# Attention scores: masking moved from a PE mask matmul to a fused DVE add-and-reduce, with in-place exponentials and the transposed-probability copies moved to ACT

A Trainium2 kernel in raw Bass, reviewed for correctness before it was run.

## The reference

~~~python
import jax, jax.numpy as jnp
from jax import lax
import numpy as np
D_MODEL = 1024
BATCH = 1
SEQ = 512
DEPTH = 2
N_A_LAYERS = DEPTH // 2
N_B_LAYERS = DEPTH - N_A_LAYERS
D_FF = 2816
RMS_EPS = 1e-6
RWKV_HEAD_DIM = 64
RWKV_HEADS = D_MODEL // RWKV_HEAD_DIM
D_DECAY_LORA = 64
D_AAA_LORA = 64
D_MV_LORA = 32
D_GATE_LORA = 64
GN_EPS = 64e-5
DIL_GROUPS = ((128, 1), (512, 4), (2048, 16))
N_GROUPS = len(DIL_GROUPS)
ATTN_HEAD_DIM = 64
ATTN_HEADS = D_MODEL // ATTN_HEAD_DIM
Q_WIDTH = N_GROUPS * ATTN_HEADS * ATTN_HEAD_DIM
NEG_INF = -1e30
kernel_name = "rwkv7_yoco_dilated_macaron"
def rms_norm(x, g):
    xf = x.astype(jnp.float32)
    y = xf * lax.rsqrt(jnp.mean(xf * xf, axis=-1, keepdims=True) + RMS_EPS)
    return (y * g.astype(jnp.float32)).astype(x.dtype)
def swiglu(h, w_in, w_out):
    gate, up = jnp.split(h @ w_in, 2, axis=-1)
    return (jax.nn.silu(gate) * up) @ w_out
def token_shift(x):
    return jnp.pad(x, ((0, 0), (1, 0), (0, 0)))[:, :-1]
def rwkv7_recurrence(r, decay, k, v, a, b):
    Bsz, T, H, N = r.shape
    def step(S, inp):
        r_t, w_t, k_t, v_t, a_t, b_t = inp
        sa = jnp.einsum('bhij,bhj->bhi', S, a_t)
        S = S * w_t[:, :, None, :] + sa[..., None] * b_t[:, :, None, :] + v_t[..., None] * k_t[:, :, None, :]
        y = jnp.einsum('bhij,bhj->bhi', S, r_t)
        return S, y
    xs = tuple(jnp.moveaxis(t.astype(jnp.float32), 1, 0) for t in (r, decay, k, v, a, b))
    S0 = jnp.zeros((Bsz, H, N, N), jnp.float32)
    _, ys = lax.scan(step, S0, xs)
    return jnp.moveaxis(ys, 0, 1)
def rwkv7_time_mix(h, v_first, vres, mu, w_rkv, w0, w1, w2, a0, a1, a2, g1, g2,
                   k_k, k_a, r_k, ln_w, ln_b, w_o):
    Bsz, T, C = h.shape
    heads = lambda t: t.reshape(Bsz, T, RWKV_HEADS, RWKV_HEAD_DIM)
    xx = token_shift(h) - h
    xr, xw, xk, xv, xa, xg = [h + xx * mu[j] for j in range(6)]
    r = xr @ w_rkv[0]
    k = xk @ w_rkv[1]
    v = xv @ w_rkv[2]
    w = -jax.nn.softplus(-(w0 + jnp.tanh(xw @ w1) @ w2)) - 0.5
    decay = jnp.exp(-jnp.exp(w.astype(jnp.float32)))
    if vres is None:
        v_first = v
    else:
        v0, v1, v2 = vres
        v = v + (v_first - v) * jax.nn.sigmoid(v0 + (xv @ v1) @ v2)
    a = jax.nn.sigmoid(a0 + (xa @ a1) @ a2)
    g = jax.nn.sigmoid(xg @ g1) @ g2
    kk = heads(k * k_k).astype(jnp.float32)
    kk = kk / jnp.maximum(jnp.linalg.norm(kk, axis=-1, keepdims=True), 1e-12)
    k = k * (1.0 + (a - 1.0) * k_a)
    rh, kh, vh = heads(r), heads(k), heads(v)
    y = rwkv7_recurrence(rh, heads(decay), kh, vh, -kk, kk * heads(a))
    mean = jnp.mean(y, axis=-1, keepdims=True)
    var = jnp.mean(jnp.square(y - mean), axis=-1, keepdims=True)
    y = ((y - mean) * lax.rsqrt(var + GN_EPS)).reshape(Bsz, T, C) * ln_w + ln_b
    bonus = jnp.sum(rh * kh * r_k, axis=-1, keepdims=True) * vh
    y = y.astype(h.dtype) + bonus.reshape(Bsz, T, C)
    return (y * g) @ w_o, v_first
def dilated_group_attention(q, k, v, window, dilation):
    Bsz, T, H, Dh = q.shape
    blk = window // dilation
    Tp = -(-T // window) * window
    M = Tp // dilation
    NB = M // blk
    def to_blocks(t):
        t = jnp.pad(t, ((0, 0), (0, Tp - T), (0, 0), (0, 0)))
        t = t.reshape(Bsz, M, dilation, H, Dh).transpose(0, 2, 1, 3, 4)
        return t.reshape(Bsz, dilation, NB, blk, H, Dh)
    def with_prev(t):
        prev = jnp.pad(t, ((0, 0), (0, 0), (1, 0), (0, 0), (0, 0), (0, 0)))[:, :, :-1]
        return jnp.concatenate([prev, t], axis=3)
    def from_blocks(t):
        t = t.reshape((Bsz, dilation, M) + t.shape[4:])
        t = jnp.swapaxes(t, 1, 2).reshape((Bsz, Tp) + t.shape[3:])
        return t[:, :T]
    qb, kb, vb = to_blocks(q), to_blocks(k), to_blocks(v)
    ks, vs = with_prev(kb), with_prev(vb)
    s = jnp.einsum('brnqhd,brnkhd->brnhqk', qb, ks).astype(jnp.float32)
    qi = jnp.arange(blk)[:, None]
    kj = jnp.arange(2 * blk)[None, :]
    band = (kj >= qi) & (kj <= qi + blk)
    mask = band[None] & ((jnp.arange(NB)[:, None, None] > 0) | (kj >= blk)[None])
    s = jnp.where(mask[None, None, :, None], s, NEG_INF)
    m = jnp.max(s, axis=-1, keepdims=True)
    p = jnp.exp(s - m)
    l = jnp.sum(p, axis=-1, keepdims=True)
    o = jnp.einsum('brnhqk,brnkhd->brnqhd', p / l, vs.astype(jnp.float32))
    lse = jnp.swapaxes((m + jnp.log(l))[..., 0], -1, -2)
    return from_blocks(o), from_blocks(lse)
def shared_kv(x, kv_norm, w_kv, k_gain):
    Bsz, T, _ = x.shape
    kv = (rms_norm(x, kv_norm) @ w_kv).reshape(Bsz, T, 2, N_GROUPS, ATTN_HEADS, ATTN_HEAD_DIM)
    k = rms_norm(kv[:, :, 0], k_gain[:, None, :])
    return k, kv[:, :, 1]
def dilated_attention_mixer(h, k_sh, v_sh, w_q, q_gain, w_o):
    Bsz, T, _ = h.shape
    q = (h @ w_q).reshape(Bsz, T, N_GROUPS, ATTN_HEADS, ATTN_HEAD_DIM)
    q = rms_norm(q, q_gain[:, None, :]) * ATTN_HEAD_DIM ** -0.5
    outs, lses = [], []
    for g, (win, dil) in enumerate(DIL_GROUPS):
        o, lse = dilated_group_attention(q[:, :, g], k_sh[:, :, g], v_sh[:, :, g], win, dil)
        outs.append(o)
        lses.append(lse)
    alpha = jax.nn.softmax(jnp.stack(lses, axis=0), axis=0)
    o = jnp.sum(alpha[..., None] * jnp.stack(outs, axis=0), axis=0)
    return o.reshape(Bsz, T, ATTN_HEADS * ATTN_HEAD_DIM).astype(h.dtype) @ w_o
def setup_inputs(seed: int = 0) -> dict:
    key = jax.random.key(seed)
    ks = iter(jax.random.split(key, 40))
    f32 = jnp.float32
    D, F, NA, NB = D_MODEL, D_FF, N_A_LAYERS, N_B_LAYERS
    H, N = RWKV_HEADS, RWKV_HEAD_DIM
    def nrm(shape, scale):
        return jax.random.normal(next(ks), shape, f32) * scale
    def gain(shape):
        return 1.0 + nrm(shape, 0.02)
    def unif(shape, lo, hi):
        return jax.random.uniform(next(ks), shape, f32, lo, hi)
    return {
        "x": nrm((BATCH, SEQ, D), 1.0),
        "ffn_norm": gain((DEPTH, 2, D)),
        "ffn_w_in": nrm((DEPTH, 2, D, 2 * F), D ** -0.5),
        "ffn_w_out": nrm((DEPTH, 2, F, D), F ** -0.5),
        "mix_norm": gain((DEPTH, D)),
        "rwkv_mu": unif((NA, 6, D), 0.0, 1.0),
        "rwkv_w_rkv": nrm((NA, 3, D, D), D ** -0.5),
        "rwkv_w0": unif((NA, D), -5.0, -1.0),
        "rwkv_w1": nrm((NA, D, D_DECAY_LORA), D ** -0.5),
        "rwkv_w2": nrm((NA, D_DECAY_LORA, D), 0.1 * D_DECAY_LORA ** -0.5),
        "rwkv_a0": nrm((NA, D), 0.1),
        "rwkv_a1": nrm((NA, D, D_AAA_LORA), D ** -0.5),
        "rwkv_a2": nrm((NA, D_AAA_LORA, D), 0.5 * D_AAA_LORA ** -0.5),
        "rwkv_v0": 1.0 + nrm((NA - 1, D), 0.1),
        "rwkv_v1": nrm((NA - 1, D, D_MV_LORA), D ** -0.5),
        "rwkv_v2": nrm((NA - 1, D_MV_LORA, D), 0.5 * D_MV_LORA ** -0.5),
        "rwkv_g1": nrm((NA, D, D_GATE_LORA), D ** -0.5),
        "rwkv_g2": nrm((NA, D_GATE_LORA, D), D_GATE_LORA ** -0.5),
        "rwkv_k_k": 0.85 + nrm((NA, D), 0.05),
        "rwkv_k_a": 1.0 + nrm((NA, D), 0.05),
        "rwkv_r_k": nrm((NA, H, N), 0.1),
        "rwkv_ln_w": gain((NA, D)),
        "rwkv_ln_b": nrm((NA, D), 0.02),
        "rwkv_w_o": nrm((NA, D, D), D ** -0.5),
        "kv_norm": gain((D,)),
        "w_kv": nrm((D, 2 * Q_WIDTH), D ** -0.5),
        "k_norm": gain((N_GROUPS, ATTN_HEAD_DIM)),
        "attn_w_q": nrm((NB, D, Q_WIDTH), D ** -0.5),
        "q_norm": gain((NB, N_GROUPS, ATTN_HEAD_DIM)),
        "attn_w_o": nrm((NB, ATTN_HEADS * ATTN_HEAD_DIM, D), (ATTN_HEADS * ATTN_HEAD_DIM) ** -0.5),
    }
def reference(x, ffn_norm, ffn_w_in, ffn_w_out, mix_norm, rwkv_mu, rwkv_w_rkv, rwkv_w0,
              rwkv_w1, rwkv_w2, rwkv_a0, rwkv_a1, rwkv_a2, rwkv_v0, rwkv_v1, rwkv_v2,
              rwkv_g1, rwkv_g2, rwkv_k_k, rwkv_k_a, rwkv_r_k, rwkv_ln_w, rwkv_ln_b, rwkv_w_o,
              kv_norm, w_kv, k_norm, attn_w_q, q_norm, attn_w_o):
    v_first = None
    k_sh = None
    v_sh = None
    for l in range(DEPTH):
        x = x + 0.5 * swiglu(rms_norm(x, ffn_norm[l, 0]), ffn_w_in[l, 0], ffn_w_out[l, 0])
        h = rms_norm(x, mix_norm[l])
        if l < N_A_LAYERS:
            vres = None if l == 0 else (rwkv_v0[l - 1], rwkv_v1[l - 1], rwkv_v2[l - 1])
            y, v_first = rwkv7_time_mix(h, v_first, vres, rwkv_mu[l], rwkv_w_rkv[l], rwkv_w0[l],
                                        rwkv_w1[l], rwkv_w2[l], rwkv_a0[l], rwkv_a1[l], rwkv_a2[l],
                                        rwkv_g1[l], rwkv_g2[l], rwkv_k_k[l], rwkv_k_a[l], rwkv_r_k[l],
                                        rwkv_ln_w[l], rwkv_ln_b[l], rwkv_w_o[l])
        else:
            i = l - N_A_LAYERS
            y = dilated_attention_mixer(h, k_sh, v_sh, attn_w_q[i], q_norm[i], attn_w_o[i])
        x = x + y
        x = x + 0.5 * swiglu(rms_norm(x, ffn_norm[l, 1]), ffn_w_in[l, 1], ffn_w_out[l, 1])
        if l == N_A_LAYERS - 1:
            k_sh, v_sh = shared_kv(x, kv_norm, w_kv, k_norm)
    return x
_drawn_inputs = setup_inputs
def setup_inputs(seed=0):
    import zlib
    import numpy as np
    out = dict(_drawn_inputs(seed))
    spreads = {}
    factors = {'ffn_norm': 3.323,
     'mix_norm': 2.884,
     'rwkv_w1': 8.0,
     'rwkv_w2': 8.0,
     'rwkv_k_k': 3.06,
     'rwkv_ln_w': 5.329,
     'rwkv_ln_b': 5.223,
     'kv_norm': 8.0,
     'k_norm': 8.0,
     'q_norm': 8.0}
    for name, (base, spread) in spreads.items():
        noise = np.random.default_rng([zlib.crc32(name.encode()), seed]).standard_normal(out[name].shape)
        drawn = base * np.exp(spread * noise) if base else spread * noise
        out[name] = __import__('jax').numpy.asarray(drawn.astype(out[name].dtype))
    for name, factor in factors.items():
        out[name] = (out[name] * factor).astype(out[name].dtype)
    return out
~~~

## The kernel before

This version passed the check below.

Parts that the change does not touch are left out, as marked.

~~~python
from contextlib import ExitStack
import numpy as np
import concourse.bass as bass
from concourse import mybir
F32 = mybir.dt.float32
F32R = mybir.dt.float32r
ALU = mybir.AluOpType
ACT = mybir.ActivationFunctionType
AX = mybir.AxisListType
BF16 = mybir.dt.bfloat16
NEG = -1e30
P = 128
SLOTS = 4
LEAD = SLOTS - 1
CHUNK = 1024
KV_PHASE = 3
LEVELS = 6
ORDER = """
    ktok-1.0 btok-1.0 ynorm-2.0 tu+0.0 s-1.0 flip+0.0 gs+0.3 inv-1.0 state-1.3 kp+2.0 z-1.1 kka+1.0
    zs-2.1 decay-2.1 xs+0.3 bkb+2.0 lift+0.1 tw+0.0 zwza+1.0 ta+0.0 uscan+1.0 join+0.1 dec+0.0 zs-2.2
    decay-2.2 state-1.4 gs+0.4 uscan+1.1 s-1.1 kkp+1.0 lift+0.2 z-1.2 inv-1.1 flip+0.1 bkk+2.0 state-1.5
    bsp+0.0 s-1.2 join+0.2 root-3.0 xs+0.4 z-1.3 lift+0.3 bv+0.0 flip+0.2 arr+1.0 s-1.3 state-1.6
# ... lines 23 to 29 left out
EARLY = ("zwza", "tw", "ta", "dec", "undec", "pscan", "uscan", "pend", "tk", "kkp", "kk", "kka", "kp", "ara", "arr",
         "bkb", "bkk", "rk")
SPLIT_AT = ("tw", "dec", "ta", "undec")
WO_TAIL = [(k, m) for k in range(2) for m in (3, 4, 2, 6, 7)] + [(0, 5), (1, 5)] + [(2, m) for m in (3, 4, 2, 6, 7, 5)]
# ... lines 34 to 56 left out
def build(nc, a, out, lo=0, upto=99):
    x_in = a["x"]
    _, T, D = x_in.shape
    KT = D // P
    FF = a["ffn_w_out"].shape[2]
    FT = FF // P
    TB = T // P
    EPS = 1e-6
    GROUPS = FT // 2
    G_CHUNKS = KT // 2
    FFN_CHUNKS = GROUPS * G_CHUNKS + FT
    assert T == 512 and D == 1024 and FT % 2 == 0 and GROUPS % 2 == 1 and (FT - 2) % SLOTS == 0
    ctx = ExitStack()
    with ctx:
        def sb(name, shape, dt=F32):
            return ctx.enter_context(nc.sbuf_tensor(name, shape, dt))
        def sem(name):
            return ctx.enter_context(nc.semaphore(name))
        GN_EPS = 64e-5
        psum = ctx.enter_context(nc.psum_tensor("bank", [P, 8, 512], F32))
        bank = [psum[:, i, :] for i in range(8)]
        def tensors(stack, **shapes):
            return [stack.enter_context(nc.sbuf_tensor(n, [P, *sh], dt)) for n, (sh, dt) in shapes.items()]
        CH, HD = 64, 64
        NC, UNITS = T // CH, 2 * TB
        K_SQ_AT = 3 * KT * P + 32 + KT * (T + 1) + 12 * T
# ... lines 83 to 98 left out
        HT, KP = T // 2, KT // 2
# ... lines 100 to 136 left out
        NG = a["k_norm"].shape[0]
        HEADS = D // HD
        with ExitStack() as c:
# ... lines 140 to 142 left out
                values, probs, probs_t = tensors(
                    c2, values=((2, NG, TB, P), F32), probs=((2, 2, 2, 2 * P), F32), probs_t=((2, 2, 4, P), F32))
            with ExitStack() as c3:
                (spread_w,) = tensors(c3, spread_w=((2, 2, TB, 2, HD), F32))
            _, q_all = tensors(c, xg_again=((2 * KT, T), F32), q_all=((KT, NG, T), F32))
            with ExitStack() as c4:
                stage, raw, raw_sq, group_stat = tensors(
                    c4, stage=((2, 4, T), F32), raw=((TB, T), F32), raw_sq=((2, T), F32), group_stat=((4, 8 * TB), F32))
            with ExitStack() as c5:
                (keys,) = tensors(c5, keys=((2, NG, T), F32))
            with ExitStack() as c6:
                (o_hl,) = tensors(c6, o_hl=((KT, 2, T), F32R))
            (_, masks_f, masks_bf, ident_bf, select, onehot, penalty, sums, picked, turned, joint) = tensors(
                c, o_again=((KT, 2, T), F32), masks_f=((3, P), F32), masks_bf=((4, T), BF16), ident_bf=((P,), BF16),
                select=((TB, P), F32), onehot=((TB,), F32), penalty=((TB,), F32),
                sums=((2, TB, 2, HEADS), F32), picked=((TB, 2 * HEADS, TB), F32), turned=((TB, 2 * HEADS), F32),
                joint=((8, TB, HEADS), F32))
        k_dram = nc.dram_tensor("k_dram", (NG, KT, P, T), F32, kind="Internal").ap()
        v_dram = nc.dram_tensor("v_dram", (NG, TB, P, D), F32, kind="Internal").ap()
        PAR = {}
        vectors = []
        for l in range(2):
            for s in range(2):
                vectors.append((f"ffn{l}{s}", a["ffn_norm"][l, s]))
        for l in range(2):
            vectors.append((f"mix{l}", a["mix_norm"][l]))
# ... lines 169 to 179 left out
        ROWS_A = P // KT
        def col(name, k):
            return par[:, PAR[name] + k:PAR[name] + k + 1]
        PAR_QK = len(vectors) * KT
        PAR_LOADS = [(PAR["ffn00"], 4, a["ffn_norm"].rearrange("l s d -> (l s d)")),
# ... lines 185 to 187 left out
        PAR_EXT = PAR_QK + 2 * NG
# ... lines 189 to 205 left out
        EVENTS = dict(
# ... lines 207 to 210 left out
        S = {name: sem(f"rwkv_{name}") for name in EVENTS}
# ... lines 212 to 327 left out
        def update_dve(dve, ph):
# ... lines 329 to 371 left out
            for i in range(first, KT):
# ... lines 373 to 376 left out
                if ph["ssq"] is not None:
                    add_squares(i)
        def update_act(act, ph, first=0, end=KT):
            u, p, st = ph["x"], ph["prep"], ph["stat"]
            for i in range(first, end):
# ... lines 382 to 385 left out
                if p is not None:
                    act.activation(xg_hi[:, m], x[:, m], ACT.Copy, scale=col(ph["gain"], m)).then_inc(xg_hi_ready, 1)
                if st is not None:
                    if KT * ph["ssq"] + i >= 2:
# ... lines 390 to 403 left out
        def spread_squares_pe(pe, ph):
            pe.wait_ge(ssq_ready, KT * (ph["ssq"] + 1))
            pe.wait_ge(x_new, KT * (ph["x"] + 1))
            if ph["cols"] is not None:
                pe.wait_ge(var_ready, ph["cols"] + 1)
            pe.matmul(bank[7][:, :], ones[:, :], ssq[:, :], start=True, stop=True).then_inc(squares_spread, 1)
        def rstd_dve(dve, ph):
            n = ph["rstd"]
# ... lines 412 to 443 left out
        IN_ORDER = tuple(range(KT))
        PLAIN = 3
        TILES = FT - 2 * PLAIN
        WT_CHUNKS = 2 * TILES
        AHEAD = 6
        NORMED_STEPS = KT + 4
# ... lines 450 to 530 left out
        def normed_dve(dve, ph):
# ... lines 532 to 543 left out
            dve.tensor_tensor(s4, a12, s2, ALU.subtract).then_inc(sums_step, 1)
        def normed_places(own, summed):
            return [own[:, :, 0, first], summed[:, 0], summed[:, 1], own[:, :, 1, first], own[:, :, 0, second],
                    summed[:, 2], own[:, :, 1, second]]
# ... lines 548 to 562 left out
        def hid_high(act, ph, k, i=None):
            base, c1 = ph["nth"] * FT, out_start(ph)
            act.wait_ge(hid_done, base + min(k + AHEAD + 1, FT) if k < AHEAD else base + FT)
            if k >= 2:
                act.wait_ge(w_used, plus(c1 + max(k - SLOTS + 1, 0) if k >= AHEAD else c1, i, SLOTS))
            act.activation(hid_slot(k)[0], hid_source(k, i), ACT.Copy).then_inc(hid_hi_ready, 1)
        def hid_low(dve, ph, k, i=None):
# ... lines 570 to 737 left out
        def ffn_pe(pe, ph):
            c0, base = ph["c0"], ph["nth"] * FT
            cs, c1 = seven_start(ph), out_start(ph)
            if ph["update"] is None:
                pe.wait_ge(v_even, 2 * (KEYS_GROUPS - 1))
                pe.wait_ge(v_odd, 2 * (KEYS_GROUPS - 1))
            def group(c, g, half, first=False):
                for j in range(G_CHUNKS):
                    s = (c + j) % SLOTS
# ... lines 747 to 762 left out
                    last.then_inc(w_used, 1)
            def product(n, o, weight, name, js=(0, 1), start=False):
                if n == 0:
                    pe.wait_ge(normed_lo_ready, 7 * ph["nth"] + name + 1)
# ... lines 767 to 776 left out
                return last
            def own(at):
                return lambda s, e: (w_hi[:, s, e * 512 + at * P:e * 512 + (at + 1) * P],
                                     w_lo[:, s, e * 512 + at * P:e * 512 + (at + 1) * P])
# ... lines 781 to 784 left out
            def seven(n, i=None):
# ... lines 786 to 790 left out
                pe.wait_ge(hid_done, plus(base + 2 * PLAIN + (-2 if n == 0 else n - 1), i, 2))
                product(n, c11, b11, A11, start=True).then_inc(product_done, 1)
                product(n, p5, t1, S1, start=True).then_inc(product_done, 1)
                read(1)
                product(n, c21, t2, S2).then_inc(product_done, 1)
# ... lines 796 to 811 left out
            with pe.Fori(0, TILES // 2 - 1) as i:
                for u in range(2):
                    seven(2 + u, i)
            def rows(k, start=False, stop=False, i=None):
                c = c1 + k
                wait_lo(pe, c, i, SLOTS)
# ... lines 818 to 833 left out
        def start_load(sp, load_chunks):
# ... lines 835 to 840 left out
            for i, v in enumerate((a["k_norm"], a["q_norm"][0])):
                row = PAR_QK - P + i * NG
                for half in range(2):
                    sp.dma_start(par_rows[row:row + NG, 1, half * HD:(half + 1) * HD], v).then_inc(par_landed, 16)
            load_chunks(range(1, G_CHUNKS))
        def start_pool(pool):
            pool.memset(ident[:, :], 0.0).then_inc(id_zero, 1)
            pool.wait_ge(id_zero, 1)
            pool.affine_select(out=ident[:, :], in_=ident[:, :], compare_op=ALU.not_equal, fill=1.0, base=0,
                               pattern=[[-1, P]], channel_multiplier=1).then_inc(const_ready, 1)
            pool.memset(ones[:, :], 1.0).then_inc(const_ready, 1)
        def start_pe(pe):
# ... lines 853 to 861 left out
            rows_b = PAR_EXT - P
            pe.transpose(bank[0][:, 0:P], par_rows[:, 0, :], ident[:, :]).then_inc(par_turned, 1)
            pe.transpose(bank[1][:, 0:rows_b], par_rows[0:rows_b, 1, :], ident[0:rows_b, 0:rows_b]).then_inc(par_turned, 1)
        def start_act(act):
            rows_b = PAR_EXT - P
# ... lines 867 to 871 left out
        HD = 64
        PAIRS_H = D // P
        CH = 64
        NC = T // CH
        UNITS = 2 * TB
        MIX_W, MIX_A, MIX_G, MIX_K, MIX_R, MIX_V = 1, 4, 5, 2, 0, 3
        MIXES = [MIX_K, MIX_R, MIX_V]
        MIX_TILES = len(MIXES) * KT
        RING = 4
        RWKV_CONSTS = 6 + 9 + 1
        FIRST_BANKS = (3, 4, 6, 7, 5, 0, 2, 1)
        DECAY = float(np.exp(-0.5))
# ... lines 884 to 887 left out
        HALF = 7 * KT + NG
# ... lines 889 to 897 left out
        def mix_act(act, n, c0):
            j, k, s = MIXES[n // KT], n % KT, n % RING
            act.wait_ge(h_ready, k + 1)
            if n >= RING:
                act.wait_ge(mix_lo_ready, n - RING + 1)
            act.activation(mixed[:, s], h[:, k, 0:T], ACT.Copy, scale=col(f"mu{j}", k)).then_inc(shift_scaled, 1)
        def mix_dve(dve, n):
            j, k, s = MIXES[n // KT], n % KT, n % RING
# ... lines 906 to 914 left out
        def mix_lo_dve(dve, n):
            s = n % RING
            dve.wait_ge(mix_hi_ready, n + 1)
            dve.tensor_tensor(mix_lo[:, s], mixed[:, s], mix_hi[:, s].bitcast(F32),
                              ALU.subtract).then_inc(mix_lo_ready, 1)
        def lora_places(own):
            return ((MIX_W, lora_wa[:, 1 - own, :, 0:HD]), (MIX_A, lora_wa[:, 1 - own, :, HD:P]),
                    (MIX_G, lora_g[:, :, (1 - own) * HD:(2 - own) * HD]))
        def scale_lora_dve(dve):
            dve.wait_ge(lora_landed, 16 * 3)
            for _, own in lora_places(1):
                gain = par[:, PAR["mix0"]:PAR["mix0"] + KT]
                dve.tensor_tensor(own, own, gain.unsqueeze(2).to_broadcast([P, KT, HD]), ALU.mult).then_inc(rwkv_const, 1)
            dve.wait_ge(rwkv_const, 6 + 3)
            for (j, own), (_, shifted) in zip(lora_places(1), lora_places(0)):
# ... lines 930 to 933 left out
            for (_, own), (_, shifted) in zip(lora_places(1), lora_places(0)):
                dve.tensor_tensor(own, own, shifted, ALU.subtract).then_inc(rwkv_const, 1)
        def before_rwkv_dve(dve, ph):
            dve.tensor_scalar(par_ext(0, 6 * KT), par[:, PAR["mu0"]:PAR["mu0"] + 6 * KT], -1.0, 1.0,
# ... lines 938 to 952 left out
        def rwkv_load(sp, ph):
# ... lines 954 to 957 left out
            for (_, own), name in zip(lora_places(1), ("rwkv_w1", "rwkv_a1", "rwkv_g1")):
                sp.dma_start(own, a[name][0].rearrange("(k p) n -> p k n", p=P)).then_inc(lora_landed, 16)
            sp.wait_ge(x_new, KT * (ph["x"] + 1))
            sp.dma_start(lora2[0:HD, 0], a["rwkv_w2"][0]).then_inc(lora_landed, 16)
# ... lines 962 to 1162 left out
        WORK = dict(zwza=["zw", "za"], kkp=["kk"], bsp=["bs"], un=["ub", "uk"], tu=["btok", "ktok"], ba=["ba0", "ba1"],
# ... lines 1164 to 1168 left out
        WORK_BANKS, SCAN_BANKS = (0, 1, 2), (0, 1)
# ... lines 1170 to 1180 left out
        READS = dict(act=dict(tw=["zw"], ta=["za"], bs=["bs"], btok=["btok"], ktok=["ktok"], baa=["ba0"], ys=["yt"],
# ... lines 1182 to 1197 left out
        def work_full(eng, q, *names):
            if q >= 0:
                eng.wait_ge(work_done, max(work_at[q, w] for w in names) + 1)
        def read_work(ins, q, w):
            ins.then_inc(work_read[read_at[q, w][0]], 1)
# ... lines 1203 to 1220 left out
        LEVEL_BANK = 3
# ... lines 1222 to 1232 left out
        def zwza_pe(pe, q, _):
            work_free(pe, q, "zw")
            work_free(pe, q, "za")
            pe.matmul(work_bank(q, "zw")[:, :], lora2[0:HD, 0, q * P:(q + 1) * P], lora_u[0:HD, 0],
                      start=True, stop=True).then_inc(work_done, 1)
            pe.matmul(work_bank(q, "za")[:, :], lora2[HD:P, 0, q * P:(q + 1) * P], lora_u[HD:P, 0],
                      start=True, stop=True).then_inc(work_done, 1)
        def tw_act(act, q, _):
            work_full(act, q, "zw")
# ... lines 1242 to 1277 left out
        def kkp_pe(pe, q, _):
# ... lines 1279 to 1282 left out
            pe.matmul(work_bank(q, "kk")[:, :], sel[0:HD, q, :], inorms_padded,
                      start=True, stop=True).then_inc(work_done, 1)
        def kk_dve(dve, q, _):
            work_full(dve, q, "kk")
# ... lines 1287 to 1652 left out
        def gp_pe(pe, q, _):
            work_free(pe, q, "gate")
            pe.matmul(work_bank(q, "gate")[:, :], lora2[HD:P, 1, q * P:(q + 1) * P], lora_u[HD:P, 1],
                      start=True, stop=True).then_inc(work_done, 1)
        def ys_act(act, q, _):
            work_full(act, q, "yt")
# ... lines 1659 to 1673 left out
        STEP_PE = dict(zwza=zwza_pe, kkp=kkp_pe, bsp=bsp_pe, un=un_pe, tu=tu_pe,
                       lift=lift_pe, flip=flip_pe, join=join_pe, ba=ba_pe, open=open_pe, z=z_pe, s=s_pe, ytp=ytp_pe,
                       gp=gp_pe)
        STEP_ACT = dict(tw=tw_act, ta=ta_act, dec=dec_act, undec=undec_act, pend=pend_act, tk=tk_act, decay=decay_act, bs=bs_act,
                        btok=btok_act, ktok=ktok_act, inv=inv_act, baa=bax_act, zs=zs_act, yt=yt_act, ysq=ysq_act,
                        root=root_act, ys=ys_act, yhi=yhi_act)
        STEP_DVE = dict(pscan=pscan_dve, uscan=uscan_dve, kk=kk_dve, kka=kka_dve, ara=ara_dve,
                        arr=arr_dve, amb=amb_dve, amk=amk_dve, gs=gs_dve, xs=xs_dve, bad=bax_dve, state=state_dve,
                        ysum=ysum_dve, ycen=ycen_dve, yvar=yvar_dve, ynorm=ynorm_dve, weigh_last=weigh_dve, joined_last=joined_dve, yg=yg_dve, ylo_last=ylast_dve)
        STEP_POOL = dict(kp=kp_pool, bkb=bkb_pool, bkk=bkk_pool, rk=rk_pool, odd=odd_pool, bv=bv_pool, weigh=weigh_pool, joined=joined_pool, ylo=ylo_pool)
        def pool_masks(pool):
            count = 0
            def chain(ins):
                nonlocal count
                count += 1
# ... lines 1689 to 1789 left out
        COLS = 512
        HALVES = D // COLS
        QKV_CHUNKS = KT // 2
        KEYS_GROUPS = NG * HALVES
# ... lines 1794 to 1799 left out
        KV_GROUPS = [(kind, g, hf) for gs in ((0,), tuple(range(1, NG))) for kind in "kv" for g in gs for hf in range(HALVES)]
        Q_GROUPS = [("q", g, hf) for g in range(NG) for hf in range(HALVES)]
        NORMED = {("k", g, hf): g * HALVES + hf for g in range(NG) for hf in range(HALVES)}
# ... lines 1803 to 1836 left out
        def regroup_act(act, ph, gi, j):
# ... lines 1838 to 1840 left out
            for k in (2 * j, 2 * j + 1):
                act.activation(regrouped(xg_hi[:, k]), strided(x[:, k]), ACT.Copy,
                               scale=col(ph["gain"], k)).then_inc(xg_hi_ready, 1)
        def regroup_dve(dve, ph, gi):
            if gi != first_regrouped(ph) - 1:
# ... lines 1846 to 1867 left out
        def qkv_pe(pe, ph):
# ... lines 1869 to 1886 left out
                                        pe.wait_ge(rstd_step, 2 * ph["rstd"] + 1)
                            ts = slice(b * P, (b + 1) * P)
                            last = products_turned(pe, bank[4 * (gi % 2) + b][:, :], c % SLOTS, kk * COLS,
                                                   xg_hi[:, k, ts], xg_lo[:, k, ts], k == 0, k == KT - 1)
                            if gi == 0 and j == 2:
                                mean_square_pe(pe, ph, kk * TB + b)
                    last.then_inc(w_used, 1)
                    if gi == 0 and j == 3 and ph["groups"] is KV_GROUPS:
                        spread_squares_pe(pe, ph)
                    if j == 1:
                        turn_group_pe(pe, ph, gi - 1)
            if ph["groups"] is Q_GROUPS:
                pe.wait_ge(attn_const, ATTN_CONSTS)
                pe.wait_ge(staged_odd, 2 * (2 * KEYS_GROUPS - 1))
                pe.wait_ge(staged_even, 2 * (2 * KEYS_GROUPS - 1))
                for i in range(2):
                    scores_pe(pe, i)
            turn_group_pe(pe, ph, len(ph["groups"]) - 1)
        def qkv_act(act, ph):
            act.wait_ge(root_ready, ph["cols"] + 1)
            for gi, (kind, g, hf) in enumerate(ph["groups"]):
                end = ph["c0"] + (gi + 1) * QKV_CHUNKS
                last_group = gi == len(ph["groups"]) - 1
                if ph["groups"] is KV_GROUPS and gi == 1:
                    rstd_act(act, ph)
# ... lines 1912 to 1918 left out
                if kind == "v":
# ... lines 1920 to 1922 left out
                    for b in range(0, TB, 2):
                        act.activation(stage[:, gi % 2, b], bank[4 * (gi % 2) + b][:, :], ACT.Copy,
                                       scale=rs_col(g, b)).then_inc(v_even, 1)
                    continue
                n = NORMED[kind, g, hf]
                for b in range(TB):
                    if TB * n + b >= 2:
                        act.wait_ge(group_summed, TB * n + b - 1)
                    act.activation(raw_sq[:, b % 2], bank[4 * (gi % 2) + b][:, :], ACT.Square,
                                   scale=rs_col(g, b)).then_inc(group_squared, 1)
                act.wait_ge(group_inv, n + 1)
                act.activation(group_stat[:, 3, :], group_stat[:, 2, :], ACT.Sqrt).then_inc(group_root, 1)
# ... lines 1935 to 1950 left out
        def qkv_dve(dve, ph):
# ... lines 1952 to 1956 left out
            for gi, (kind, g, hf) in enumerate(ph["groups"]):
# ... lines 1958 to 1980 left out
                dve.reciprocal(group_stat[:, 2, :], group_stat[:, 1, :]).then_inc(group_inv, 1)
                dve.wait_ge(group_root, n + 1)
                for b in range(TB):
                    if n > 0:
                        dve.wait_ge(group_turned, TB * (n - 1) + b + 1)
                    dve.scalar_tensor_tensor(raw[:, b].rearrange("p (h d) -> p h d", d=HD),
                                             bank[4 * (gi % 2) + b][:, :].rearrange("p (h d) -> p h d", d=HD), rs_col(g, b),
                                             group_stat[:, 3, b * 8:(b + 1) * 8].unsqueeze(2).to_broadcast([P, 8, HD]),
                                             ALU.mult, ALU.mult).then_inc(group_normed, 1)
                if kind == "q" and gi == 2:
                    attn_consts_dve(dve)
                if kind == "q" and gi == len(ph["groups"]) - 1:
                    for i in range(2):
                        negmax_dve(dve, i)
                for b in range(1, TB, 2):
                    dve.wait_ge(group_turned, TB * n + b + 1)
                    if kind == "k" and gi >= 2 and b == 1:
                        dve.wait_ge(stored[gi % 2], 16 * stores_before(ph, gi))
                    dst, src = group_place(kind, g, hf, gi, b)
                    if kind == "k":
                        i = dve.tensor_scalar(dst, src, par_ext(7 * KT + g), None, ALU.mult)
                    else:
                        i = dve.tensor_copy(dst, src)
                    i.then_inc(staged_odd, 1)
        def qkv_pool(pool, ph):
# ... lines 2006 to 2020 left out
        UNITS_A = [(q, f, half) for q in range(PAIRS_H) for f in range(2) for half in range(2)]
        NU = len(UNITS_A)
        WO_ORDER = (4, 5, 6, 7, 0, 1, 2, 3)
# ... lines 2024 to 2037 left out
        MASK_STEPS = 4 + TB
        def attn_consts_dve(dve):
            dve.wait_ge(attn_mask_step, MASK_STEPS)
            n = 0
            def chain(ins):
                nonlocal n
                n += 1
                ins.then_inc(attn_const, 1)
                dve.wait_ge(attn_const, n)
            chain(dve.tensor_reduce(onehot[:, :], ident[:, :].rearrange("p (j r) -> p r j", r=TB), AX.X, ALU.add))
            chain(dve.tensor_scalar(penalty[:, :], onehot[:, :], -NEG, NEG, ALU.mult, ALU.add))
            chain(dve.tensor_tensor(masks_f[:, 2].rearrange("p (j r) -> p j r", r=TB),
                                    masks_f[:, 0].rearrange("p (j r) -> p j r", r=TB),
                                    penalty[:, :].unsqueeze(1).to_broadcast([P, P // TB, TB]), ALU.add))
            chain(dve.tensor_copy(ident_bf[:, :], ident[:, :]))
            causal, band, dilated = range(3)
            for i, parts in enumerate([(None, causal, band, causal), (band, causal, band, causal),
                                       (causal, dilated) * 2, (causal, dilated) * 2]):
                for j, part in enumerate(parts):
                    dst = masks_bf[:, i, j * P:(j + 1) * P]
                    chain(dve.memset(dst, NEG) if part is None else dve.tensor_copy(dst, masks_f[:, part]))
        ATTN_CONSTS = 4 + 16
        def load_keys(sp, q):
            for g in range(NG):
                sp.dma_start(keys[:, q % 2, g], k_dram[g, q]).then_inc(keys_landed[q % 2], 16)
        def attn_load(sp, ph):
            qkv_load(sp, ph)
            for j in range(SLOTS):
                load_wo(sp, ph, j)
            sp.wait_ge(w_used, ph["c0"] + len(Q_GROUPS) * QKV_CHUNKS)
            for q in range(PAIRS_H):
                if q >= 2:
                    sp.wait_ge(pv_done, 4 * (q - 1))
                    load_keys(sp, q)
                for g in range(NG):
                    sp.dma_start(values[:, q % 2, g], v_dram[g, :, :, q * P:(q + 1) * P].rearrange("b p n -> p b n")
                                 ).then_inc(values_landed[q % 2][min(g, 1)], 16)
            for j in range(SLOTS, KT):
                load_wo(sp, ph, j)
        def load_wo(sp, ph, j):
            k, first = j % SLOTS * 2, 0 if j >= SLOTS else COLS
            load_chunk(sp, ph["c0"] + len(Q_GROUPS) * QKV_CHUNKS + j, [
                (a["attn_w_o"][0, (k + kk) * P:(k + kk + 1) * P, first:first + COLS],
                 lambda slot, kk=kk: slot[:, kk * COLS:(kk + 1) * COLS]) for kk in range(2)])
        def score_bank(i, hh):
            return bank[2 * (i % 2) + hh]
        def scores_pe(pe, i):
            q, f, half = UNITS_A[i]
            if f == 0 and half == 0:
                pe.wait_ge(keys_landed[q % 2], 16 * NG * (q // 2 + 1))
            for hh in range(2):
                if i >= 2:
                    pe.wait_ge(p_ready, 4 * (i - 2) + 2 * hh + 2)
                pe.matmul(score_bank(i, hh)[:, :], ident_bf[:, :], masks_bf[:, 2 * f + half], start=True, stop=False)
            for b in (2 * half, 2 * half + 1):
                blk = slice(b * P, (b + 1) * P)
                if f == 0:
                    parts = [(0, (max(b - 1, 0), b + 1))]
                else:
                    parts = [(1, (b, b + 1)), (2, (b, b + 1))]
                for g, (k0, k1) in parts:
                    at = (b % 2) * 256 + (P if g == 2 or f == 0 and b == 0 else 0)
                    for hh in range(2):
                        rows = slice(hh * HD, (hh + 1) * HD)
                        last = pe.matmul(score_bank(i, hh)[:, at:at + (k1 - k0) * P], q_all[rows, q, g, blk],
                                         keys[rows, q % 2, g, k0 * P:k1 * P], start=False,
                                         stop=b % 2 == 1 and g != 1)
                        if b % 2 == 1 and g != 1:
                            last.then_inc(scores_done, 1)
        def turn_pe(pe, i):
            for hh in range(2):
                if i >= 1:
                    pe.wait_ge(turn_read[hh], i)
                pe.wait_ge(p_ready, 4 * i + 2 * hh + 2)
                for n in range(4):
                    last = pe.transpose(bank[4 + hh][:, n * P:(n + 1) * P],
                                        probs[:, i % 2, hh, n // 2, n % 2 * P:n % 2 * P + P], ident[:, :])
                last.then_inc(turn_done[hh], 1)
        def pv_pe(pe, i):
            q, f, half = UNITS_A[i]
            if half == 0:
                if q >= 1:
                    pe.wait_ge(u_copied[f], q)
                if i == NU - 2:
                    pe.wait_ge(picked_done, TB)
                pe.wait_ge(values_landed[q % 2][f], 16 * (1 if f == 0 else 2) * (q // 2 + 1))
            for hh in range(2):
                pe.wait_ge(turn_read[hh], i + 1)
            for e in range(2):
                b = 2 * half + e
                for kb in range(2):
                    if f == 0 and b == 0 and kb == 0:
                        continue
                    for hh in range(2):
                        cols = slice(hh * HD, (hh + 1) * HD)
                        v = values[:, q % 2, 0, b - 1 + kb, cols] if f == 0 else values[:, q % 2, 1 + kb, b, cols]
                        last = pe.matmul(bank[6 + f][cols, b * P:(b + 1) * P], v, probs_t[:, i % 2, hh, 2 * e + kb],
                                         start=kb == 0 or (f == 0 and b == 0), stop=kb == 1)
            last.then_inc(pv_done, 1)
        def spread_weights_pe(pe, q):
            pe.wait_ge(spread_source, 2 * (q + 1))
# ... lines 2139 to 2147 left out
        BATCHES = ((0, HEADS - 2, 0, 7), (HEADS - 2, HEADS, 2 * HEADS - 4, 3))
# ... lines 2149 to 2162 left out
        def differences_dve(dve, n):
# ... lines 2164 to 2166 left out
            dve.wait_ge(picked_done, TB * (n + 1))
            dve.tensor_reduce(turned[:, :, at:at + cols], picked[:, :, at:at + cols, :], AX.X, ALU.add).then_inc(merged, 1)
            dve.wait_ge(merged, 10 * n + 1)
            dve.tensor_tensor(joint[:, 0, :, h0:h1], neg0, neg1, ALU.min).then_inc(merged, 1)
            dve.wait_ge(merged, 10 * n + 2)
            dve.tensor_tensor(joint[:, 1, :, h0:h1], joint[:, 0, :, h0:h1], neg0, ALU.subtract).then_inc(merged, 1)
            dve.tensor_tensor(joint[:, 2, :, h0:h1], joint[:, 0, :, h0:h1], neg1, ALU.subtract).then_inc(merged, 1)
        def joint_exps_act(act, n):
            h0, h1, _, _ = BATCHES[n]
            act.wait_ge(merged, 10 * n + 4)
            act.activation(joint[:, 3:5, :, h0:h1], joint[:, 1:3, :, h0:h1], ACT.Exp).then_inc(exps_ready, 1)
        def weights_dve(dve, n):
            h0, h1, at, _ = BATCHES[n]
            sum0, sum1 = sums[:, 0, :, 1, h0:h1], turned[:, :, at + h1 - h0:at + 2 * (h1 - h0)]
            dve.wait_ge(exps_ready, n + 1)
            dve.tensor_tensor(joint[:, 5, :, h0:h1], joint[:, 3, :, h0:h1], sum0, ALU.mult).then_inc(merged, 1)
            dve.tensor_tensor(joint[:, 6, :, h0:h1], joint[:, 4, :, h0:h1], sum1, ALU.mult).then_inc(merged, 1)
            dve.wait_ge(merged, 10 * n + 6)
            dve.tensor_tensor(joint[:, 5, :, h0:h1], joint[:, 5, :, h0:h1], joint[:, 6, :, h0:h1],
                              ALU.add).then_inc(merged, 1)
            dve.wait_ge(merged, 10 * n + 7)
            dve.reciprocal(joint[:, 7, :, h0:h1], joint[:, 5, :, h0:h1]).then_inc(merged, 1)
            dve.wait_ge(merged, 10 * n + 8)
            for f in range(2):
                dve.tensor_tensor(joint[:, 1 + f, :, h0:h1], joint[:, 3 + f, :, h0:h1], joint[:, 7, :, h0:h1],
                                  ALU.mult).then_inc(merged, 1)
        def attn_pe(pe, ph):
# ... lines 2194 to 2196 left out
            for i in range(2, NU + 2):
# ... lines 2198 to 2204 left out
                if i == NU - 2:
                    pe.wait_ge(p_ready, 4 * (NU - 4))
                    pe.wait_ge(u_copied[1], PAIRS_H - 1)
                    convert_pe(pe, 0)
                if i == NU:
                    pe.wait_ge(p_ready, 4 * NU)
                    convert_pe(pe, 1)
            c0 = ph["c0"] + len(Q_GROUPS) * QKV_CHUNKS
# ... lines 2213 to 2223 left out
            for q in range(PAIRS_H):
                if q + 2 < PAIRS_H:
                    spread_weights_pe(pe, q + 2)
                if q == 0:
                    for i in range(2):
                        pe.wait_ge(turn_read[i], NU)
                        pe.wait_ge(u_copied[i], PAIRS_H)
                pe.wait_ge(o_lo_ready, q + 1)
                wo_row(q // 2, q % 2, q, 4)
            pe.wait_ge(weighted, 3 * PAIRS_H)
            for k in range(KT):
                wo_row(SLOTS + k // 2, k % 2, k, 0)
        def exps_act(act, i):
            q, f, half = UNITS_A[i]
            for hh in range(2):
                act.wait_ge(negmax_ready, 2 * i + hh + 1)
                if i >= 2:
                    act.wait_ge(turn_done[hh], i - 1)
                head = 2 * q + hh
                for e in range(2):
                    b = 2 * half + e
                    act.activation(probs[:, i % 2, hh, e], score_bank(i, hh)[:, e * 256:e * 256 + 256], ACT.Exp,
                                   bias=sums[:, f, b, 0, head:head + 1],
                                   accum_out=sums[:, f, b, 1, head:head + 1]).then_inc(p_ready, 1)
        def attn_act(act, ph):
            qkv_act(act, ph)
            for i in range(1, NU + 1):
                if i < NU:
                    exps_act(act, i)
                if i == SLOTS:
                    split_hi(act, ph["c0"] + len(Q_GROUPS) * QKV_CHUNKS + LEAD)
                act.wait_ge(turn_done[0], i)
                if i >= 3:
                    act.wait_ge(pv_done, i - 2)
                act.activation(probs_t[:, (i - 1) % 2, 0], bank[4][:, :].rearrange("p (n t) -> p n t", t=P),
                               ACT.Copy).then_inc(turn_read[0], 1)
            joint_exps_act(act, 0)
            c = ph["c0"] + len(Q_GROUPS) * QKV_CHUNKS + LEAD
            def spread(q):
                if q >= 2:
                    act.wait_ge(w_spread, q - 1)
                if q == PAIRS_H - 1:
                    act.wait_ge(merged, 20)
                for f in range(2):
                    act.activation(spread_w[:, q % 2, f], joint[:, 1 + f, :, 2 * q:2 * q + 2].unsqueeze(3).to_broadcast(
                        [P, TB, 2, HD]), ACT.Copy).then_inc(spread_source, 1)
            act.wait_ge(merged, 10)
            act.wait_ge(pv_done, NU)
            for q in range(2):
                spread(q)
# ... lines 2274 to 2278 left out
                if q == 1:
                    joint_exps_act(act, 1)
                if q in (5, 7) and c + q // 2 - 1 < CHUNKS:
                    split_hi(act, c + q // 2 - 1)
            if c + 3 < CHUNKS:
                split_hi(act, c + 3)
            update_act(act, ph["next"], 0, 4)
            split_hi_run(act, c + 4, min(KT - 4, CHUNKS - c - 4))
        def negmax_dve(dve, i):
            q, f, half = UNITS_A[i]
            for hh in range(2):
                dve.wait_ge(scores_done, 2 * i + hh + 1)
                dve.tensor_reduce(sums[:, f, 2 * half:2 * half + 2, 0, 2 * q + hh],
                                  score_bank(i, hh)[:, :].rearrange("p (b k) -> p b k", b=2),
                                  AX.X, ALU.max, negate=True).then_inc(negmax_ready, 1)
        def attn_dve(dve, ph):
            qkv_dve(dve, ph)
            for i in range(1, NU + 2):
                if 2 <= i < NU:
                    negmax_dve(dve, i)
                if i <= NU:
                    dve.wait_ge(turn_done[1], i)
                    if i >= 3:
                        dve.wait_ge(pv_done, i - 2)
                    dve.tensor_copy(probs_t[:, (i - 1) % 2, 1], bank[5][:, :].rearrange("p (n t) -> p n t", t=P)
                                    ).then_inc(turn_read[1], 1)
                if i >= 2:
                    q, f, half = UNITS_A[i - 2]
                    if half == 1:
                        dve.wait_ge(pv_done, i - 1)
                        src, dst = bank[6 + f][:, :], q_all[:, q, f, :]
                        if f == 1:
                            src = src.rearrange("p (r m) -> p m r", r=TB)
                            dst = dst.rearrange("p (m r) -> p m r", r=TB)
                        dve.tensor_copy(dst, src).then_inc(u_copied[f], 1)
                if i == NU - 1:
                    pick_dve(dve, 0)
                    differences_dve(dve, 0)
# ... lines 2317 to 2343 left out
        STORES = ((0, 4), (4, 6), (6, 8))
# ... lines 2345 to 2359 left out
        def end_store(sp, ph):
            for m0, m1 in STORES:
                sp.wait_ge(y_ready, min(m1, KT - 1))
                if m1 == KT:
                    sp.wait_ge(y_right_ready, 1)
                cols = slice(m0 * P, m1 * P)
                sp.dma_start(out[0].rearrange("(b p) n -> p b n", p=P)[:, :, cols], x_rows[:, :, cols]).then_inc(y_stored, 16)
            sp.wait_ge(y_stored, 16 * len(STORES))
        def ffn(n, scale):
            return dict(n=n, gain=f"ffn{n // 2}{n % 2}", scale=scale, stats=1, chunks=FFN_CHUNKS,
                        load=ffn_load, act=ffn_act, pool=ffn_pool, dve=ffn_dve, pe=ffn_pe)
# ... lines 2371 to 2416 left out
        CHUNKS = c
# ... lines 2418 to 2464 left out
_INS = ["x", "ffn_norm", "ffn_w_in", "ffn_w_out", "mix_norm", "rwkv_mu", "rwkv_w_rkv", "rwkv_w0", "rwkv_w1",
        "rwkv_w2", "rwkv_a0", "rwkv_a1", "rwkv_a2", "rwkv_g1", "rwkv_g2", "rwkv_k_k", "rwkv_k_a", "rwkv_r_k",
        "rwkv_ln_w", "rwkv_ln_b", "rwkv_w_o", "kv_norm", "w_kv", "k_norm", "attn_w_q", "q_norm", "attn_w_o"]
def kernel(**inputs):
# ... lines 2469 to 2472 left out
    for name in _INS:
        arrays[f"in_{name}"] = np.ascontiguousarray(inputs[name])
        args[name] = nc.dram_tensor(f"in_{name}", arrays[f"in_{name}"].shape, F32, kind="ExternalInput").ap()
    out = nc.dram_tensor("out_x", inputs["x"].shape, F32, kind="ExternalOutput").ap()
# ... lines 2477 to 2479 left out
~~~

## The change

The change removes the bf16 identity matmul that seeded each score bank with its mask. Each score matmul now stands alone, and DVE adds the mask, negates and takes the row minimum in one `tensor_tensor_reduce`, writing the negated masked scores into `probs` and the negated row maximum into `sums`. ACT then exponentiates `probs` in place with `scale=-1.0`, so the score banks are free as soon as DVE has read them. The missing previous block of block 0 is skipped instead of masked, and ACT takes over the `probs_t` copy from bank 5 to offset the extra DVE work.

~~~diff
--- before.py
+++ after.py
@@ -151,10 +151,10 @@
             with ExitStack() as c5:
                 (keys,) = tensors(c5, keys=((2, NG, T), F32))
             with ExitStack() as c6:
                 (o_hl,) = tensors(c6, o_hl=((KT, 2, T), F32R))
-            (_, masks_f, masks_bf, ident_bf, select, onehot, penalty, sums, picked, turned, joint) = tensors(
-                c, o_again=((KT, 2, T), F32), masks_f=((3, P), F32), masks_bf=((4, T), BF16), ident_bf=((P,), BF16),
+            (_, masks_f, masks_bf, select, onehot, penalty, sums, picked, turned, joint) = tensors(
+                c, o_again=((KT, 2, T), F32), masks_f=((3, P), F32), masks_bf=((4, T), BF16),
                 select=((TB, P), F32), onehot=((TB,), F32), penalty=((TB,), F32),
                 sums=((2, TB, 2, HEADS), F32), picked=((TB, 2 * HEADS, TB), F32), turned=((TB, 2 * HEADS), F32),
                 joint=((8, TB, HEADS), F32))
         k_dram = nc.dram_tensor("k_dram", (NG, KT, P, T), F32, kind="Internal").ap()
@@ -1895,9 +1895,8 @@
                         spread_squares_pe(pe, ph)
                     if j == 1:
                         turn_group_pe(pe, ph, gi - 1)
             if ph["groups"] is Q_GROUPS:
-                pe.wait_ge(attn_const, ATTN_CONSTS)
                 pe.wait_ge(staged_odd, 2 * (2 * KEYS_GROUPS - 1))
                 pe.wait_ge(staged_even, 2 * (2 * KEYS_GROUPS - 1))
                 for i in range(2):
                     scores_pe(pe, i)
@@ -1989,8 +1988,9 @@
                                              ALU.mult, ALU.mult).then_inc(group_normed, 1)
                 if kind == "q" and gi == 2:
                     attn_consts_dve(dve)
                 if kind == "q" and gi == len(ph["groups"]) - 1:
+                    dve.wait_ge(attn_const, ATTN_CONSTS)
                     for i in range(2):
                         negmax_dve(dve, i)
                 for b in range(1, TB, 2):
                     dve.wait_ge(group_turned, TB * n + b + 1)
@@ -2048,16 +2048,15 @@
             chain(dve.tensor_scalar(penalty[:, :], onehot[:, :], -NEG, NEG, ALU.mult, ALU.add))
             chain(dve.tensor_tensor(masks_f[:, 2].rearrange("p (j r) -> p j r", r=TB),
                                     masks_f[:, 0].rearrange("p (j r) -> p j r", r=TB),
                                     penalty[:, :].unsqueeze(1).to_broadcast([P, P // TB, TB]), ALU.add))
-            chain(dve.tensor_copy(ident_bf[:, :], ident[:, :]))
             causal, band, dilated = range(3)
             for i, parts in enumerate([(None, causal, band, causal), (band, causal, band, causal),
                                        (causal, dilated) * 2, (causal, dilated) * 2]):
                 for j, part in enumerate(parts):
                     dst = masks_bf[:, i, j * P:(j + 1) * P]
                     chain(dve.memset(dst, NEG) if part is None else dve.tensor_copy(dst, masks_f[:, part]))
-        ATTN_CONSTS = 4 + 16
+        ATTN_CONSTS = 3 + 16
         def load_keys(sp, q):
             for g in range(NG):
                 sp.dma_start(keys[:, q % 2, g], k_dram[g, q]).then_inc(keys_landed[q % 2], 16)
         def attn_load(sp, ph):
@@ -2086,10 +2085,9 @@
             if f == 0 and half == 0:
                 pe.wait_ge(keys_landed[q % 2], 16 * NG * (q // 2 + 1))
             for hh in range(2):
                 if i >= 2:
-                    pe.wait_ge(p_ready, 4 * (i - 2) + 2 * hh + 2)
-                pe.matmul(score_bank(i, hh)[:, :], ident_bf[:, :], masks_bf[:, 2 * f + half], start=True, stop=False)
+                    pe.wait_ge(negmax_ready, 4 * (i - 2) + 2 * hh + 2)
             for b in (2 * half, 2 * half + 1):
                 blk = slice(b * P, (b + 1) * P)
                 if f == 0:
                     parts = [(0, (max(b - 1, 0), b + 1))]
@@ -2099,18 +2097,23 @@
                     at = (b % 2) * 256 + (P if g == 2 or f == 0 and b == 0 else 0)
                     for hh in range(2):
                         rows = slice(hh * HD, (hh + 1) * HD)
                         last = pe.matmul(score_bank(i, hh)[:, at:at + (k1 - k0) * P], q_all[rows, q, g, blk],
-                                         keys[rows, q % 2, g, k0 * P:k1 * P], start=False,
-                                         stop=b % 2 == 1 and g != 1)
+                                         keys[rows, q % 2, g, k0 * P:k1 * P], start=True, stop=True)
                         if b % 2 == 1 and g != 1:
                             last.then_inc(scores_done, 1)
+        def key_blocks(i, first, last):
+            q, f, half = UNITS_A[i]
+            return (max(first, 1) if f == 0 and half == 0 else first), last
+        def block_columns(i, e):
+            n0, n1 = key_blocks(i, 2 * e, 2 * e + 2)
+            return slice((n0 - 2 * e) * P, (n1 - 2 * e) * P), slice(n0 * P, n1 * P)
         def turn_pe(pe, i):
             for hh in range(2):
                 if i >= 1:
                     pe.wait_ge(turn_read[hh], i)
                 pe.wait_ge(p_ready, 4 * i + 2 * hh + 2)
-                for n in range(4):
+                for n in range(*key_blocks(i, 0, 4)):
                     last = pe.transpose(bank[4 + hh][:, n * P:(n + 1) * P],
                                         probs[:, i % 2, hh, n // 2, n % 2 * P:n % 2 * P + P], ident[:, :])
                 last.then_inc(turn_done[hh], 1)
         def pv_pe(pe, i):
@@ -2235,16 +2238,14 @@
                 wo_row(SLOTS + k // 2, k % 2, k, 0)
         def exps_act(act, i):
             q, f, half = UNITS_A[i]
             for hh in range(2):
-                act.wait_ge(negmax_ready, 2 * i + hh + 1)
-                if i >= 2:
-                    act.wait_ge(turn_done[hh], i - 1)
                 head = 2 * q + hh
                 for e in range(2):
                     b = 2 * half + e
-                    act.activation(probs[:, i % 2, hh, e], score_bank(i, hh)[:, e * 256:e * 256 + 256], ACT.Exp,
-                                   bias=sums[:, f, b, 0, head:head + 1],
+                    act.wait_ge(negmax_ready, 4 * i + 2 * hh + e + 1)
+                    p = probs[:, i % 2, hh, e, block_columns(i, e)[0]]
+                    act.activation(p, p, ACT.Exp, scale=-1.0, bias=sums[:, f, b, 0, head:head + 1],
                                    accum_out=sums[:, f, b, 1, head:head + 1]).then_inc(p_ready, 1)
         def attn_act(act, ph):
             qkv_act(act, ph)
             for i in range(1, NU + 1):
@@ -2256,8 +2257,11 @@
                 if i >= 3:
                     act.wait_ge(pv_done, i - 2)
                 act.activation(probs_t[:, (i - 1) % 2, 0], bank[4][:, :].rearrange("p (n t) -> p n t", t=P),
                                ACT.Copy).then_inc(turn_read[0], 1)
+                act.wait_ge(turn_done[1], i)
+                act.activation(probs_t[:, (i - 1) % 2, 1], bank[5][:, :].rearrange("p (n t) -> p n t", t=P),
+                               ACT.Copy).then_inc(turn_read[1], 1)
             joint_exps_act(act, 0)
             c = ph["c0"] + len(Q_GROUPS) * QKV_CHUNKS + LEAD
             def spread(q):
                 if q >= 2:
@@ -2287,22 +2291,21 @@
         def negmax_dve(dve, i):
             q, f, half = UNITS_A[i]
             for hh in range(2):
                 dve.wait_ge(scores_done, 2 * i + hh + 1)
-                dve.tensor_reduce(sums[:, f, 2 * half:2 * half + 2, 0, 2 * q + hh],
-                                  score_bank(i, hh)[:, :].rearrange("p (b k) -> p b k", b=2),
-                                  AX.X, ALU.max, negate=True).then_inc(negmax_ready, 1)
+                if i >= 2:
+                    dve.wait_ge(turn_done[hh], i - 1)
+                head = 2 * q + hh
+                for e in range(2):
+                    own, both_blocks = block_columns(i, e)
+                    dve.tensor_tensor_reduce(probs[:, i % 2, hh, e, own], score_bank(i, hh)[:, both_blocks],
+                                             masks_bf[:, 2 * f + half, both_blocks], -1.0, 3.0e38, ALU.add, ALU.min,
+                                             sums[:, f, 2 * half + e, 0, head:head + 1]).then_inc(negmax_ready, 1)
         def attn_dve(dve, ph):
             qkv_dve(dve, ph)
             for i in range(1, NU + 2):
                 if 2 <= i < NU:
                     negmax_dve(dve, i)
-                if i <= NU:
-                    dve.wait_ge(turn_done[1], i)
-                    if i >= 3:
-                        dve.wait_ge(pv_done, i - 2)
-                    dve.tensor_copy(probs_t[:, (i - 1) % 2, 1], bank[5][:, :].rearrange("p (n t) -> p n t", t=P)
-                                    ).then_inc(turn_read[1], 1)
                 if i >= 2:
                     q, f, half = UNITS_A[i - 2]
                     if half == 1:
                         dve.wait_ge(pv_done, i - 1)
~~~

## The check

The check is the build for the chip, then a run in the instruction-level simulator with its race detector on. The run must end, and the outputs must be finite and agree with the reference within bounds. The ways it can end:

A. it passes
B. a data race: two accesses to the same memory (SBUF, PSUM or DRAM) that nothing orders, a PSUM bank conflict among them
C. a semaphore race: a wait that different increments can meet, or an increment or clear that is not ordered with a wait and can change what the wait sees
D. deadlock or hang: instructions wait on each other for ever, whether the build finds the cycle, the simulator stops, or the run times out
E. NaN or inf turns up in an output or on the way
F. wrong values: finite, but they differ from the reference by more than the check allows
G. a read of memory that was never written or still holds another tile's data, or an access out of bounds
H. the build refuses the kernel: no space, an operand or instruction that the hardware rules do not allow, or a check of the builder such as low-precision accumulation
I. the chip stops the program with an error

## The review, before the run

**Score banks 0–3.** PE writes them and now only DVE `negmax_dve` reads them.
- Each unit makes four `negmax_ready` increments, in the order hh0e0, hh0e1, hh1e0, hh1e1. PE waits for `4 * (i - 2) + 2 * hh + 2`, which is the second increment of the matching hh, so both halves of the bank have been read.
- `scores_done` still gets one increment per hh. DVE may read bank `2*(i%2)` while PE finishes the other bank, so there is no collision.
- `convert_pe(1)`, apparently into bank 3 by `BATCHES`, waits for `p_ready` at `4 * NU`. ACT reaches that only after the last `negmax_ready`, so DVE has finished.

**Flags.** Every score matmul has `start=True, stop=True` on its own columns. The PSUM page of the Trainium skill says such a start clears bits over the bank and leaves data alone. Nothing accumulates afterwards, so earlier columns stay valid.

**`probs`.** DVE writes, ACT rewrites in place, PE transposes.
- DVE to ACT: `4 * i + 2 * hh + e + 1`, exactly the matching reduce.
- ACT to PE: `p_ready` at `4 * i + 2 * hh + 2`, unchanged.
- PE to DVE reuse: `turn_done[hh]` at `i - 1` means unit i-2 has been transposed.
- `probs` appears to overlay `xg_again`, and units 0 and 1 now write it earlier, from DVE. Those writes wait for `scores_done`, and `scores_pe` follows every projection matmul on PE, so the last xg reads are over.

**Skipped block.** For f=0, half=0, e=0, `block_columns` gives columns 128:256 for `probs`, bank and mask, matching `at = P`.
- `turn_pe` runs n = 1..3, so the unwritten quarter of `probs` is never read.
- ACT still copies all of banks 4 and 5, including columns 0:128. Those hold finite data from earlier PE work (for unit 0, the last projection group), ordered by `turn_done`.
- `pv_pe` skips f=0, b=0, kb=0, so the stale quarter of `probs_t` is not used.

**`probs_t` half 1.** ACT now makes `turn_read[1]`, once per unit, NU in all. The `pv_done` wait just above covers reuse of both halves. PE waits are unchanged.

**Deadlock.**
- `negmax(i)` needs scores(i) and turn(i-2).
- `scores(i)` needs `negmax(i-2)`.
- turn(i-1) needs exps(i-1) and the copies of unit i-2.
- ACT waits for turn(i-1) only after exps(i).

Every edge goes to an earlier trip or an earlier point of the same trip. The PE loop body is partly hidden, but DVE and ACT indices pin turn(i-1) and pv(i-2).

**Constants.** The chain has 3 + 16 = 19 increments, equal to the new `ATTN_CONSTS`. PE lost its `attn_const` wait, but no longer reads the masks. Its ordering after the Pool masks survives through `staged_odd` at 22, which DVE reaches after `attn_consts_dve`.

**`sums`.** Column 0 is now written per block. `differences_dve` is ordered after it through negmax, ACT, `p_ready`, PE convert and `picked_done`.

**Numerics.** DVE writes -(s + mask), and the minimum is -max. ACT computes exp(s + mask - max). Masked entries become at most about 2e30, below 3.0e38, and their exponential is 0. Each row keeps its diagonal. Scores and outputs stay fp32, and the bf16 mask holds 0 exactly.

**Operands.** One PSUM input, one SBUF input and an SBUF output is legal. All start at partition 0.

**Layout.** Dropping `ident_bf` moves `select` and later tensors down 256 bytes. They shift into neighbours of the same attention block, and space only shrinks. Overlays from other phases are not all visible.

**Least trust.** The positional call `tensor_tensor_reduce(..., -1.0, 3.0e38, ALU.add, ALU.min, accum)` deserves least. It relies on the argument order, on the scale applying before the reduction, on `min` as the reducing op, and on mixed fp32/bf16 inputs. A different reading would give a refused build or wrong values. The sign of `scale=-1.0` in the exponential and the 3.0e38 seed fit the intended reading.

Chances: A 75%, B 5%, C 1%, D 2%, E 1%, F 5%, G 2%, H 8%, I 1%.

Forecast: A.

## The result

The version passed the check. It also gave the right result on a Trainium2 chip.

## Which parts matter

Each of these was run through the same check:

- the change without its part at lines 2260 to 2304 (from `joint_exps_act(act, 0)`) of the kernel before: read memory that it had not written, or went out of bounds ("RuntimeError: Attempt to read data for sbuf tensor probs (id: 90) accessed memory that's potentially conflicting with /   - xg_hi (line 79, ")

## Why

The left-out run shows that DVE's write of `probs` is needed. Without the part from line 2260 to 2304, DVE never writes `probs`, while `exps_act` still reads it in place. The check then stopped on `Attempt to read data for sbuf tensor probs (id: 90) accessed memory that's potentially conflicting with`, and the text names `xg_hi`. So `probs` does lie over `xg_hi`, and `negmax_dve` must be its first writer. That part also holds the ACT copy of bank 5 and the removal of the DVE copy, so the run does not test those separately.

**First write of `probs`.** DVE waits for `scores_done` at `2 * i + hh + 1`. On PE, `scores_pe` for units 0 and 1 comes after every projection matmul of `qkv_pe`, so PE has finished reading `xg_hi`.

**DVE to ACT.** Each unit makes four `negmax_ready` increments, and ACT waits for `4 * i + 2 * hh + e + 1`. Had the old wait `2 * i + hh + 1` stayed, unit 1, hh 0 would wait for 3. Unit 0 alone supplies that, so ACT could read `probs` before DVE wrote it (not run).

**Reuse of `probs`.** The wait `turn_done[hh]` at `i - 1` moved from ACT to DVE with the first write. It keeps unit i from overwriting the half that PE transposes for unit i-2. Whether PE's trip order alone would also keep them apart cannot be seen in the printed lines.

**Score banks.** DVE is now the only reader of the scores. PE waits for `4 * (i - 2) + 2 * hh + 2`, the second reduce of that bank. For unit 2 these values are 2 and 4.

**Start flags.** Several matmuls with `start=True` share a bank, but their columns are disjoint and nothing accumulates later. Clearing bits leaves the earlier columns' data in place.

**The absent block.** For f=0, half=0, `key_blocks` starts at 1, so DVE, ACT and `turn_pe` all leave out the first 128 columns. Had `turn_pe` kept `range(4)`, unit 0 would have read a quarter of its half of `probs` that nothing had written as `probs` (not run). ACT still copies columns 0:128 of banks 4 and 5, but `pv_pe` skips that block with `continue`.

**Bank 5.** ACT gained `act.wait_ge(turn_done[1], i)`. `turn_done[0]` alone would not cover it, because `turn_pe` fills bank 5 after bank 4. `turn_read[1]` still rises once per unit.

**Constants.** There are 3 + 16 = 19 increments and `ATTN_CONSTS` is 19. At 20, DVE would wait for ever (not run). DVE already waits after every link inside `chain`, so the new wait repeats the last one. PE no longer reads `masks_bf`.

**Numerics.** DVE stores -(s + mask), and the minimum is minus the maximum. ACT's `scale=-1.0` turns it back. The seed 3.0e38 exceeds the largest negated masked score, about 2e30. The pass supports this reading of `tensor_tensor_reduce`. Scaling only the scores would leave the mask negative in the minimum and give wrong weights (not run).

The evidence does not settle the omitted lines one by one. The trip order in `attn_pe`, the place of `exps_act` for unit 0 and the bodies of `pick_dve` and `convert_pe` are not printed. For those, the pass and a silent race detector are the evidence.

## On a chip

This version also gave the right result on a Trainium2 chip, so little is open for the conditions of that run. In general a simulator pass does not settle real engine timing. The Trainium skill's page "PSUM — Partial Sum Buffer" says the chip does not arbitrate two engines in one bank and quadrant, so the waits on `negmax_ready`, `turn_done` and `turn_read` must hold at every timing.

## The review in hindsight

The forecast was right. The deciding step was recounting `negmax_ready` as four increments per unit and matching each wait to it: `4 * (i - 2) + 2 * hh + 2` on PE and `4 * i + 2 * hh + e + 1` on ACT. It also asked who writes `probs` first. It wrote that `probs` "appears to overlay `xg_again`" and closed that with PE program order. The left-out run confirms an overlay on `xg_hi`.

It rightly ranked the positional `tensor_tensor_reduce` call as least certain, since nothing printed gave its argument order.

One question was not asked. DVE lost its own `turn_done[1]` wait in each trip, and the review did not ask what `pick_dve(dve, 0)` in trip `NU - 1` still leans on. With NU = 32, `negmax_dve` for unit 31 waits for `turn_done` at 30. That implies the exponentials of units 0 to 29, while heads 0 to 13 need only units 0 to 27. So the printed waits still cover the exponentials of batch 0. What else `pick_dve` waits for is not printed.

## What to carry to other kernels

When a stage moves to another engine, list each buffer's first writer again and move the reuse wait with it; in the simulator a buffer laid over an older one can fail at its first unwritten read, as the run with a part left out shows. When a semaphore gets more increments per trip, recount every wait on it, in every engine. When a masked block is skipped instead of masked, make the writer, the in-place step and the reader share one range, and check that the final consumer skips whatever is still copied whole. When several starting matmuls share a bank, check that their columns are disjoint and that none accumulates afterwards.
